# A change to a kernel

A Trainium2 kernel in raw Bass. Each change is traced through the code before it is run; then its result is given, and at the end why.

## The inputs

From the reference program:

~~~python
D_MODEL = 1024
BATCH = 1
SEQ = 256
DEPTH = 2
N_EVEN = (DEPTH + 1) // 2
N_ODD = DEPTH // 2
EPS = 1e-6
CONF_WIDTH = D_MODEL // 2
CONF_KERNEL = 31
LRU_WIDTH = D_MODEL // 2
LRU_HEADS = 8
LRU_HEAD_DIM = LRU_WIDTH // LRU_HEADS
LRU_CONV = 4
LRU_C = 8.0
AB_IN = 2 * CONF_WIDTH + 2 * LRU_WIDTH
AB_OUT = CONF_WIDTH + LRU_WIDTH
ML_HEADS = 8
ML_V_DIM = D_MODEL
ML_HEAD_V = ML_V_DIM // ML_HEADS
ML_HEAD_QK = ML_HEAD_V // 2
ML_QK_DIM = ML_HEADS * ML_HEAD_QK
ML_CHUNK = 64
ML_IN = 2 * ML_QK_DIM + 2 * ML_V_DIM + 2 * ML_HEADS
D_FF = int(math.ceil(8 * D_MODEL / 3 / 256)) * 256
GRID_W = 64
CTX_LEN = 256
N_Q_HEADS = 8
N_KV_HEADS = 2
GQA_GROUP = N_Q_HEADS // N_KV_HEADS
HEAD_DIM = 64
WINDOW = 128
ATT_BLOCK = 128
ROPE_BASE = 10000.0
Q_DIM = N_Q_HEADS * HEAD_DIM
KV_DIM = N_KV_HEADS * HEAD_DIM
SG_GROUPS = 8
SG_HEAD = 64
SG_WIDTH = SG_GROUPS * SG_HEAD
SG_CHUNK = 128
EVEN_IN = Q_DIM + 2 * KV_DIM + 2 * SG_WIDTH
EVEN_MIX = Q_DIM + SG_WIDTH
CONV_WIDTH = D_MODEL
def setup_inputs(seed=0):
    out = dict(first_inputs(seed))
    for name, value in second_inputs(seed + 1).items():
        if name != "x":
            out[name + "_2"] = value
    return out
def setup_inputs(seed=0):
    import zlib
    import numpy as np
    out = dict(_drawn_inputs(seed))
    spreads = {}
    factors = {'lru_b_a': 8.0,
     'lru_b_x': 8.0,
     'ctx_2': 6.314,
     'c_ctx_2': 2.826,
     'b_ada_2': 2.928,
     'g_norm2_2': 3.016,
     'attn_sink_2': 8.0,
     'g_sgu_2': 6.092,
     'b_spatial_2': 6.629,
     'b_router_group_2': 8.0,
     'b_router_expert_2': 8.0}
    for name, (base, spread) in spreads.items():
        noise = np.random.default_rng([zlib.crc32(name.encode()), seed]).standard_normal(out[name].shape)
        drawn = base * np.exp(spread * noise) if base else spread * noise
        out[name] = __import__('jax').numpy.asarray(drawn.astype(out[name].dtype))
    for name, factor in factors.items():
        out[name] = (out[name] * factor).astype(out[name].dtype)
    return out
~~~

## The kernel

This version passes the check below. Parts that the changes do not touch are left out, as marked.

~~~python
from contextlib import ExitStack
import concourse.bass as bass
from concourse import mybir
F32 = mybir.dt.float32
ALU = mybir.AluOpType
ACT = mybir.ActivationFunctionType
AX = mybir.AxisListType.X
P = 128
D = 1024
KT = D // P
T = 256
TT = T // P
DFF = 2816
FT = DFF // P
CH = 512
# ... lines 16 to 20 left out
HTL = HALF // P
CK = 31
LK = 4
QUAD = 32
ROUNDS = 8
GROUPS = 4
CPAD = ROUNDS * GROUPS + T
RPAD = LK - 1 + T
REP = CPAD - GROUPS
# ... lines 30 to 32 left out
TURNING = 8
# ... lines 34 to 63 left out
VEC_SIZES = [("pre_mix_g", 16), ("post_mix_g", 16), ("pre_ffn_g", 16), ("post_ffn_g", 16), ("ab_b_in", 16),
             ("conf_w", 4 * GROUPS * ROUNDS), ("conf_b", 4), ("ln_g", 4), ("ln_b", 4), ("lru_w", 4 * LK), ("lru_b", 4),
# ... lines 66 to 73 left out
CONST_SIZES = [("ident", P), ("below", P), ("iota", P), ("stack", QUAD), ("fold", NLOG), ("gate_fold", 16), ("cos", T), ("sin", T), ("perm", 5 * P), ("tri", T), ("mask", TT * P)]
# ... lines 75 to 89 left out
SPARE_SIZES = [("mixer_con", NCON - KEPT), ("misc", SELS), ("spatial", HEADS * P), ("gates_of_lru", 2 * HTL * P), ("spread_rows", HALF + HEADS),
               ("gate_w", KT * QUAD), ("spatial_b", T), ("const_logit", 2 * NLOG), ("const_row", 2 * NLOG)]
# ... lines 92 to 116 left out
def build(nc, a, out):
    with ExitStack() as ctx:
# ... lines 119 to 154 left out
        hot = sb("hot", [P, 2 * QUAD])
# ... lines 156 to 160 left out
        def one_hot(n, width):
            return hot[:, QUAD - 1 - n:QUAD - 1 - n + width]
# ... lines 163 to 187 left out
        cpad = region(0, HTL, CPAD)
        rpad = region(1152, HTL, RPAD)
# ... lines 190 to 193 left out
        lru_taps = region(6284, HTL * GROUPS, QUAD)
        rate = region(6284, HTL, T)
        rep_rec = region(7536, HTL * GROUPS, T)
        rep_glu = region(7536, HTL * GROUPS, REP)
# ... lines 198 to 200 left out
        conf_taps = ring[:, TAPS_SLOT, :].rearrange("p (n c) -> p n c", c=QUAD)
# ... lines 202 to 313 left out
        consts_loaded = sem("consts_loaded")
# ... lines 315 to 323 left out
        taps_spread = sem("rec_then_glu_spread")
        out_stored = sem("out_stored")
        names = ("start_act ada_raw ada_summed ada_rows squares roots x_ready x_added h_ready u_ready scaled sq_sum summed pool_step glu_gate glu "
                 "rec_in gelu_in lru_conv ada_made lru_gate lam_ready h_scaled x_squares lru_powers lru_mixed lru_taps_made tiles_convolved ln_mean "
# ... lines 328 to 334 left out
        S = {n: sem(n) for n in names}
# ... lines 336 to 339 left out
        def chunk(src, nk=KT, cols=CH):
# ... lines 341 to 346 left out
        pair_chunks = []
        def pair_chunk(i):
            pair_chunks.append(len(chunks))
# ... lines 350 to 369 left out
                two = {}
                for c in (1, 0):
                    two[c] = len(chunks)
                    chunk(a["w_ff_down"][l, s, c, :, 0:2 * n, :], nk=2 * n)
                down_chunks[l].append((two[0], two[1]))
                for i in ADA_IN_DOWN[l][s]:
                    ada_chunk(i)
        ffn_chunks(0)
        for c in range(6):
            chunk(a["ml_w_in"][c])
            if c in (1, 3):
                pair_chunk(PAIRS[1][c // 2])
        for c in range(2):
            chunk(a["ml_w_out"][c])
        ffn_chunks(1)
        chunk(a["w_even_kv"], cols=256)
        for c in (0, 2, 1):
            chunk(a["w_even"][c])
        for c in range(2):
            chunk(a["w_even_out"][c])
        unused = len(chunks)
        chunk(None)
        moe_first = [len(chunks)]
        for n in range(3 * NEXP):
            chunk(None)
        for c in (2, 4, 3, 5, 0, 1):
            chunk(a["w_odd"][c])
        for c in range(2):
            chunk(a["w_odd_out"][c])
        moe_first.append(len(chunks))
        for n in range(3 * NEXP):
            chunk(None)
        released = {}
        seam_rows = (HTL + 2 * HTL, 4, KT - 3 + 2 * 3)
        final_squares = 5 * KT + 4 + sum(seam_rows)
        def matrices(place, last):
            return [(i, w) for i in range(last + 1) for w in range(3) if place_of(w, i)[0] == place]
        def loads_of(place, half, last, last_w=2):
            of_place = [i for i, w in matrices(place, last) if i < last or w <= last_w]
            in_quarters = int(place == half == 0 and len(of_place) > 1)
            kept_apart = int(place == place_of(2, 0)[0] and half == 1)
            return len([i for i in of_place if not (half and i in WHOLE)]) + in_quarters - kept_apart
        def arrivals(n):
            for first in moe_first:
                if 0 <= n - first < 3 * NEXP:
                    place, half = (n - first) % RING // 2, (n - first) % 2
                    return int((n - first) // RING < loads_of(place, half, NEXP // 2 - 1))
            return n != unused
        def landed(n):
            return 16 * sum(arrivals(m) for m in range(n % RING, n + 1, RING))
        def place_of(w, i):
            if isinstance(i, int) and i < TURNING:
                return (3 * i + w) % PLACES, (3 * i + w) // PLACES
            return w, i - TURNING + 3 * TURNING // PLACES
        def spare_dmas(i, half):
            return 2 if half and i not in WHOLE else 1
        SPARE_DMAS = [sum(spare_dmas(i, half) for i, _ in matrices(RING // 2, TURNING - 1)) for half in range(2)]
        ADA_COPIES = (4, 2)
        PAIR_COPIES = 2
        made_by = 0
        for l in range(2):
            for n in pair_chunks[2 * l:2 * l + 2]:
                made_by += 2
                released[n] = (S["ada_made"], made_by)
            for n in ada_chunks[l]:
                made_by += 1
                released[n] = (S["ada_made"], made_by)
        def unit(l, c):
            return UNITS * l + c - FAST.start
        def slice_unit(l, s):
            return UNITS * l + len(FAST) + s
        def product_done(u, name):
            s = u % UNITS - len(FAST)
            order = ORDERS["gate" if s < 0 else "last" if s == len(DOWN_SLICES) - 1 else "down"]
            return QUARTERS * u + order.index(name) + 1
        def seeds_before(l, c):
            return (4 * len(FAST) + 1) * l + 4 * (c - FAST.start)
        def joins_before(l, c):
            return (len(FAST) + 4) * l + c - FAST.start
        def tokens_by(l, s=-1):
# ... lines 450 to 455 stand in the diff
        gate_bank = []
        router_bank = []
        block = ctx.enter_context(nc.Block())
        @block.tensor
        def _(pe):
            turn = Turns(pe)
            freed = {}
            owner = [None] * 8
            state = {"chunk": 0, "bank": 0, "stat": 0}
            mm = nc.tensor.matmul
            def open_bank(b):
                if owner[b] is not None:
                    pe.wait_ge(*owner[b])
            def close_bank(b, last, full, free, reads=1):
                turn.give(last, full)
                bank_of[full].append(b)
                freed[free] = freed.get(free, 0) + reads
                owner[b] = (free, freed[free])
            def next_bank():
                state["bank"] = (state["bank"] + 1) % 4
                open_bank(state["bank"])
                return state["bank"]
            def stat_bank():
                state["stat"] ^= 1
                open_bank(4 + state["stat"])
                return 4 + state["stat"]
            def next_chunk(n=None):
                if n is None:
                    while state["chunk"] in pair_chunks:
                        state["chunk"] += 1
                    n = state["chunk"]
                    state["chunk"] += 1
                pe.wait_ge(slot_loaded[n % RING], landed(n))
                _, nk, cols = chunks[n]
                return n, ring[:, n % RING, 0:nk * cols].rearrange("p (k c) -> p k c", k=nk)
            def release(n, full):
                released[n] = (full, turn.given[full])
            def product(w, m, rhs, full, free, ready=None, nready=KT, b=None, midway=None, halves=None):
                if b is None:
                    b = next_bank()
                else:
                    open_bank(b)
                nk = rhs.shape[1]
                for i in range(nk):
                    if ready is not None and i < nready:
                        turn.take(ready)
                    if midway is not None and i == KT // 2:
                        midway()
                    k = i
                    if halves is not None:
                        k = (i + KT // 2) % KT
                        turn.take(halves[i // (KT // 2)])
                    last = mm(ps[:, b, 0:T], w[:, k, m * P:(m + 1) * P], rhs[:, k, :],
                              start=(i == 0), stop=(i == nk - 1))
                close_bank(b, last, full, free)
                return b
            def dense(rhs, full, free, ready=None, nready=KT, spare=False):
                n, w = next_chunk()
                for m in range(w.shape[2] // P):
                    product(w, m, rhs, full, free, ready, nready, 6 + m if spare and m < 2 else None)
                    ready = None
                release(n, full)
            def stats(n=KT):
                b = stat_bank()
                for k in range(n):
                    turn.take(S["squares"])
                    last = mm(ps[:, b, 0:T], ones[:], sq[:, k, :], start=(k == 0), stop=(k == n - 1))
                close_bank(b, last, tiles_act, S["roots"])
            def ada_group(i, rows, first=False, last=False):
                turn.take(S["ada_made"], len(rows))
                if first:
                    open_bank(7)
                for g, row in enumerate(rows):
                    done = mm(ps[QUAD * g:QUAD * g + QUAD, 7, :], one_hot(i, QUAD), row, start=first, stop=last,
                              skip_group_check=True)
                if last:
                    close_bank(7, done, tiles_act, S["ada_rows"])
                else:
                    turn.give(done, S["ada_summed"])
            def made_group(l, j):
                n = len(ADA_ROWS[l])
                rows = [made[:, q % MADE, :] for q in range(GROUPS * j, min(GROUPS * (j + 1), n))]
                ada_group(j + (l == 0), rows, l == 1 and j == 0, GROUPS * (j + 1) >= n)
# ... lines 539 to 592 left out
            def four_groups(b, j, taps_of, data_of, start, stop):
                for g in range(GROUPS):
                    last = mm(ps[QUAD * g:QUAD * g + QUAD, b, 0:T], taps_of(GROUPS * j + g), data_of(GROUPS * j + g),
                              start=start, stop=stop)
                return last
            def rec_conv():
                turn.take(S["lru_taps_made"])
                pe.wait_ge(taps_spread, 16 * GROUPS * GROUPS)
                for j in range(HTL):
                    b = next_bank()
                    close_bank(b, four_groups(b, j, lambda n: lru_taps[:, n, :], lambda n: rep_rec[:, n, :], True, True),
                               tiles_act, S["lru_conv"])
            n, w = next_chunk()
            for j in range(HTL):
                product(w, j, h, tiles_dve, S["glu"])
# ... lines 608 to 611 left out
            for j in range(HTL):
                turn.take(S["lru_conv"])
# ... lines 614 to 620 left out
            pe.wait_ge(taps_spread, 2 * 16 * GROUPS * GROUPS)
            for j in range(HTL):
                b = next_bank()
                for r in range(ROUNDS):
                    last = four_groups(b, j, lambda n: conf_taps[:, ROUNDS * n + r, :],
                                       lambda n: rep_glu[:, n, GROUPS * r:GROUPS * r + T], r == 0, r == ROUNDS - 1)
# ... lines 627 to 669 left out
            def project_norm(src, ready, nready):
                dense(src, tiles_act, S["proj_copied"], ready, nready)
# ... lines 672 to 808 left out
            def ffn(l):
                ready = S["h_ready"]
                for c in (0, 5):
# ... lines 812 to 816 left out
                    for m in range(wg.shape[2] // P):
                        if c:
                            gate_bank.append(product(wg, m, h, tiles_act, S["ffn_gate_read"]))
                        product(wu, m, h, tiles_dve, S["hidden"], ready, b=None if c else (6, 0, 2, 3)[m])
                        ready = None
# ... lines 822 to 844 left out
            for k in range(KT):
                at = QUAD * (k % GROUPS)
                last = mm(ps[at:at + QUAD, b, 0:T], gw[:, k, :], h[:, k, :], start=(k < GROUPS), stop=(k >= KT - GROUPS),
# ... lines 848 to 938 left out
            def even_values(src, t, at, ready=None):
                for k in range(KT):
                    if ready is not None:
                        turn.take(ready)
# ... lines 943 to 1082 left out
            def latent_project(src, l, halves=None, ready=None):
                rows = stat_bank()
                added = []
                def router_part():
# ... lines 1087 to 1090 left out
                    for i in (j - 1, j) if j % 2 else (j,):
                        for part, cols in enumerate((slice(NGRP, NLOG), slice(0, QUAD))):
                            at = 2 * QUAD * part + QUAD * (i % 2)
                            last = mm(ps[at:at + QUAD, rows, 0:T], rw[:, l, i, cols], x[:, i, :], start=(i < 2),
# ... lines 1095 to 1097 left out
                for c in range(2):
                    n, w = next_chunk()
                    for m in range(4):
                        b = product(w, m, src, tiles_dve, S["x_added"], None if added else ready, midway=router_part if added else None,
# ... lines 1102 to 1209 left out
            def half_arrived(first, w, i, half, moved=False):
# ... lines 1211 to 1220 left out
                if place == RING // 2:
                    done = moe_first.index(first) * SPARE_DMAS[half] + sum(spare_dmas(j, half) for j, _ in matrices(place, i))
                    pe.wait_ge(piece_loaded[1 + half], START_DMAS[1 + half] + 16 * done)
                elif half == 0 or not whole:
                    done = loads_of(place, half, i, w) if known else loads_of(place, half, TURNING - 1) + i - TURNING + 1
                    pe.wait_ge(slot_loaded[n % RING], landed(n) + 16 * done)
# ... lines 1227 to 1421 left out
            latent_project(cvo, 1, ready=S["mixed"])
# ... lines 1423 to 1439 left out
        def _(sp):
# ... lines 1441 to 1458 left out
            def load_experts(l):
# ... lines 1460 to 1481 left out
                def load_quarter(quarter):
                    place, _ = place_of(1, 1)
                    s = (first + 2 * place) % RING
                    dst, src = (t.rearrange("p (e c) -> p e c", e=2)[:, :, quarter * 2 * CH:(quarter + 1) * 2 * CH]
                                for t in (ring[:, s, :], weights[1][l, 1][:, 0:SLOT]))
                    sp.dma_start(dst, src).then_inc(slot_loaded[s], 16)
                def load_early_down(tiles):
                    for t in tiles:
                        sp.dma_start(early_down[t], weights[2][l, 0][:, SLOT + t * CH:SLOT + (t + 1) * CH].rearrange(
                            "p (k c) -> p k c", k=4)).then_inc(piece_loaded[0], 16)
                def load_last_half():
                    s = (first + RING - 1) % RING
                    for part in range(2):
                        dst, src = (t.rearrange("p (e c) -> p e c", e=2)[:, :, part * 2 * CH:(part + 1) * 2 * CH]
                                    for t in (ring[:, s, :], weights[2][l, NEXP // 2 - 1][:, SLOT:2 * SLOT]))
                        sp.dma_start(dst, src).then_inc(slot_loaded[s] if part else piece_loaded[0], 16)
                second_gate = weights[0][l, 1]
                for n in range(RING) if l else (0, 1, 5, 2, 3, 4):
                    sp.wait_ge(*released[first + n - RING])
                    if n < RING - 1:
                        load_half(n // 2, 0, n % 2)
                    else:
                        load_half(0, 2, 1)
                    if n == 2 + l:
                        load_early_down(range(3))
                    if n == 3 + l:
                        sp.dma_start(yt, weights[2][l, 0][:, SLOT + 6 * CH:2 * SLOT]).then_inc(piece_loaded[0], 16)
                    if n == 3:
                        sp.dma_start(spare[:, 0:SLOT], second_gate[:, 0:SLOT]).then_inc(piece_loaded[1], 16)
                        sp.dma_start(spare[:, SLOT:SLOT + HTL * CH], second_gate[:, SLOT:SLOT + HTL * CH]).then_inc(piece_loaded[2], 16)
                sp.wait_ge(*squares_read[l])
                load_early_down(range(3, 6))
                sp.dma_start(late_half, second_gate[:, SLOT + HTL * CH:2 * SLOT]).then_inc(piece_loaded[2], 16)
                sp.wait_ge(S["crowd_ready"], l + 1)
                most = sp.value_load(crowd[0:1, 0:1])
                def pairs(done):
                    for q in range(PLACES, 3 * TURNING + 3):
                        i, w = q // 3, q % 3
                        j = q - PLACES if i < TURNING else 3 * TURNING - PLACES + w
                        if i in WHOLE:
                            sp.wait_ge(*done(j % 3, j // 3, 1))
                            load_whole(w, i)
                            continue
                        for half in range(2):
                            if (i, w, half) == (2, 0, 1):
                                continue
                            if q == PLACES and half == 0:
                                for quarter in range(2):
                                    sp.wait_ge(*done(0, 0, 0, quarter))
                                    load_quarter(quarter)
                            else:
                                sp.wait_ge(*done(j % 3, j // 3, half))
                                load_half(w, i, half)
                    with sp.Fori(TURNING + 1, WHOLE.stop) as i:
                        for w in range(3):
                            sp.wait_ge(*done(w, i - 1, 1))
                            load_whole(w, i)
                    for i in range(WHOLE.stop, NEXP // 2):
                        for w in range(3):
                            for half in range(2):
                                sp.wait_ge(*done(w, i - 1, half))
                                if (i, w, half) == (NEXP // 2 - 1, 2, 1):
                                    load_last_half()
                                else:
                                    load_half(w, i, half)
                    for n in range(first + 3 * NEXP, min(first + 3 * NEXP + RING, len(chunks))):
                        sp.wait_ge(*done((n - first) % RING // 2, NEXP // 2 - 1, 1))
                        put(n)
                def pairs_of_all_tokens():
                    sp.wait_ge(e_["all_root"], 3 + 2 * KT)
                    sp.dma_start(moved_down, weights[2][l, 0][:, SLOT:2 * SLOT]).then_inc(e_["half_done"], 16)
                    freed = (e_["gate_full"], 8), (e_["up_full"], 8), (e_["down_done"], 2)
                    pairs(lambda w, i, half, quarter=0: (freed[w][0], freed[w][1] * (i + 1)))
                def pairs_of_gathered_tokens():
                    freed = (e_["gate_half"], e_["gate_full"]), (e_["up_half"], e_["up_full"]), (e_["half_done"], e_["down_done"])
                    pairs(lambda w, i, half, quarter=None: (freed[w][half], i + 1 if w or half else i + 2 if quarter is None else quarter + 1))
                with sp.If(most > CAP):
                    pairs_of_all_tokens()
                with sp.Else():
                    pairs_of_gathered_tokens()
            load(1)
            sp.dma_start(con[:], a["con"]).then_inc(consts_loaded, 16)
            sp.wait_ge(memsets, 10)
            for g in range(2):
# ... lines 1566 to 1586 stand in the diff
                    if n == max(down_chunks[l][-1]) + 6:
                        sp.wait_ge(S["quarter_product"], UNITS * QUARTERS * (l + 1))
                        sp.dma_start(spare[:, FRONT], a["spare_front"]).then_inc(consts_loaded, 16)
                        sp.dma_start(spare[:, BACK], a["spare_back"]).then_inc(consts_loaded, 16)
                        if l == 0:
                            sp.dma_start(v_rows, a["v_rows"]).then_inc(vec_loaded, 16)
            load_experts(0)
            for n in range(moe_first[0] + 3 * NEXP + RING, moe_first[1]):
                load(n)
            load_experts(1)
        @block.gpsimd
        def _(pool):
            for dst, value in ((ones[:], 1.0), (bd, 0.0), (cpad[:, :, 0:CK - 1], 0.0), (cpad[:, :, CK - 1 + T:CPAD], 0.0), (rpad[:, :, 0:LK - 1], 0.0),
                               (eps[:], EPS), (zeros[:], 0.0), (marks[:], 0.0), (hot[:], 0.0)):
                nc.gpsimd.memset(dst, value).then_inc(memsets, 1)
            pool.wait_ge(memsets, 9)
            nc.gpsimd.memset(hot[:, QUAD - 1:QUAD], 1.0).then_inc(memsets, 1)
            turn = Turns(pool)
            def sum_squares(square_of):
                turn.take(S["sq_sum"])
                for k in range(1, KT):
                    turn.take(S["sq_sum"])
                    if k > 1:
                        turn.own(S["pool_step"])
                    turn.give(nc.gpsimd.tensor_tensor(out=ssum, in0=square_of(0) if k == 1 else ssum, in1=square_of(k), op=ALU.add),
                              S["pool_step"] if k < KT - 1 else S["summed"])
            sum_squares(lambda k: sq[:, k, :])
            turn.skip(S["sq_sum"], sum(seam_rows))
            sum_squares(lambda k: context_squares[k % 2])
            for k in range(1, KT // 2):
                pool.wait_ge(S["sq_sum"], final_squares + k + 1)
                if k > 1:
                    turn.own(S["pool_step"])
                turn.give(nc.gpsimd.tensor_tensor(out=ssum, in0=sq[:, 0, :] if k == 1 else ssum, in1=sq[:, k, :], op=ALU.add),
                          S["pool_step"])
        @block.scalar
        def _(act):
            turn = Turns(act)
            where = iter(bank_of[tiles_act])
            def A(out_, in_, f, bias=0.0, scale=1.0, **kw):
                return nc.scalar.activation(out_, in_, f, bias=bias, scale=scale, **kw)
            def tile():
                turn.take(tiles_act)
                return ps[:, next(where), :]
            def squares(src, ready=None, n=KT, done=S["squares"]):
                for k in range(n):
                    if ready is not None:
                        turn.take(ready)
                    turn.give(A(sq[:, k, :], src[:, k, :], ACT.Square), done)
            def root_table():
                A(small[:, 63:64], eps[:], ACT.Sqrt)
            def norm_root(count, to=root, s=slice(0, T)):
                turn.give(A(to[:, s], tile()[:, 0:s.stop - s.start], ACT.Sqrt, bias=eps[:], scale=1.0 / count), S["roots"])
            def new_row(g, k, t):
                turn.take(S["x_ready"])
                turn.give(A(u[:, k, half(t)], x[:, k, half(t)], ACT.Identity, scale=g[:, k:k + 1]), S["u_ready"])
                turn.give(A(sq[:, k, half(t)], x[:, k, half(t)], ACT.Square), S["x_squares"])
            def project_out(rows, s=slice(0, T)):
                y, wide = tile(), s.stop - s.start
                for i, m in enumerate(rows):
                    part = y[:, i * wide:(i + 1) * wide]
                    turn.give(A(sq[:, m, s], part, ACT.Square), S["sq_sum"])
                    turn.give(A(h[:, m, s], part, ACT.Copy), S["proj_copied"])
            def seam(g, late):
                norm_root(D, s=half(0))
                for k in range(KT):
                    if k in late:
                        project_out(late[k], half(1))
                    new_row(g, k, 0)
                    if k == 4:
                        norm_root(D, s=half(1))
                for k in range(KT):
                    new_row(g, k, 1)
                    if k == 5:
                        norm_root(D, s=half(0))
                norm_root(D, s=half(1))
            def gain(name, l):
                return v(name)[:, 8 * l:8 * l + 8]
            def ada_sums():
                turn.give(A(ada_rows, tile(), ACT.Copy), S["ada_rows"])
            def ada_out(l, pairs, rest):
                rows = tile().rearrange("p (j g i) -> p i g j", j=CH // P, g=GROUPS)
                def put(dst, src, n):
                    turn.give(A(dst.rearrange("p (i g j) -> p i g j", i=n, j=CH // P), src, ACT.Copy), S["ada_raw"])
                if pairs:
                    for w in range(2):
                        put(ada[:, 0, 8 * l:8 * l + 8, w], rows[:, 0:1, w:GROUPS:2], 1)
                if rest:
                    i = 1 - l
                    put(ada[:, 0, 16:48, 0] if l == 0 else ada[:, 1, 12:44, 0], rows[:, i:i + 2], 2)
                    put(ada[:, 1, 0:12, 0] if l == 0 else ada[:, 1, 44:48, 0], rows[:, i + 2:i + 3, 0:1 if l else 3], 1)
            for i, (k, end) in enumerate(zip(START, START[1:] + (KT,))):
                if i == 1:
                    act.wait_ge(first_gains, 16)
                if i == 2:
                    act.wait_ge(piece_loaded[0], START_DMAS[0])
                act.dma_start(x[:, k:end, :], a["x"][:, k:end, :]).then_inc(piece_loaded[i], 16)
            act.wait_ge(memsets, 10)
            for k in range(KT):
                if k in START:
                    act.wait_ge(piece_loaded[START.index(k)], START_DMAS[START.index(k)])
                turn.give(A(sq[:, k, :], x[:, k, :], ACT.Square), S["sq_sum"])
            root_table()
            act.wait_ge(vec_loaded, 16)
            norm_root(D)
            turn.give(A(silu_c[:], v("c").rearrange("p (a b) -> p a b", b=2), ACT.Sigmoid), S["start_act"])
            turn.take(S["lam_ready"])
            turn.give(A(lamt[:, 4:8], lamt[:, 0:4], ACT.Exp, scale=-1.0), achain)
            turn.own(achain)
            turn.give(A(lamt[:, 8:12], lamt[:, 4:8], ACT.Ln, bias=1.0), S["start_act"])
            b_in = v("ab_b_in")
            for j in range(HTL):
                turn.take(S["scaled"])
                turn.give(A(rpad[:, j, LK - 1:], rpad[:, j, LK - 1:], ACT.Identity, bias=b_in[:, 12 + j:13 + j]),
                          S["rec_in"])
            for j in range(HTL):
# ... lines 1703 to 1708 stand in the diff
                turn.give(A(gin[:, j, :], tile()[:, 0:T], ACT.Identity, bias=b_in[:, 8 + j:9 + j]), S["gelu_in"])
            turn.take(S["lam_ready"])
            turn.own(S["lru_gate"])
            for j in range(HTL):
                turn.give(A(rate[:, j, :], th[:, j, :], ACT.Exp, scale=lamt[:, 24 + j:25 + j]), S["lru_powers"])
            turn.own(S["lru_powers"])
            for j in range(HTL):
                turn.give(A(th[:, j, :], th[:, j, :], ACT.Tanh, scale=lamt[:, 16 + j:17 + j]), achain)
            turn.own(achain)
            turn.give(A(den_a, th, ACT.Sqrt), S["lru_powers"])
            turn.own(S["gelu_in"])
            turn.give(A(gin[:], gin[:], ACT.Gelu_apprx_tanh), S["lru_powers"])
            for j in range(HTL):
                turn.give(A(cv[:, j, :], tile()[:, 0:T], ACT.Identity, bias=v("conf_b")[:, j:j + 1]),
                          S["tiles_convolved"])
            squares(cv, S["ln_ready"], HTL)
            norm_root(HALF)
            for j in range(HTL):
                turn.take(S["ln_ready"])
                turn.give(A(sgate[:, j, :], cv[:, j, :], ACT.Sigmoid), S["ln_sigmoid"])
            def project_norm():
                root_table()
                for m in range(KT):
                    if m > HTL:
                        project_out((m,), half(0))
                    else:
                        project_out((m,))
            def down_rows(l, name, m, t, copy_first=False):
                act.wait_ge(S["quarter_product"], product_done(slice_unit(l, 2), name))
                y = ps[:, DOWN_BANKS[name], :].rearrange("p (m t) -> p m t", m=4)
                if copy_first:
                    turn.give(A(h[:, m:m + 4, half(t)], y, ACT.Copy), S["proj_copied"])
                turn.give(A(sq[:, m:m + 4, half(t)], y, ACT.Square), S["sq_sum"])
                if not copy_first:
                    turn.give(A(h[:, m:m + 4, half(t)], y, ACT.Copy), S["proj_copied"])
            def down_out(l):
                root_table()
                act.wait_ge(S["quarter_product"], product_done(slice_unit(l, 2), "P1"))
                turn.give(A(first_sums, ps[:, DOWN_BANKS["P1"], :], ACT.Copy), S["seeded"])
                ada_sums()
                down_rows(l, "P2", 0, 0)
                ada_out(l, l == 0, True)
                down_rows(l, "P4", 4, 0)
                if l:
                    down_rows(l, "P5", 4, 1, copy_first=True)
                    down_rows(l, "P3", 0, 1)
                    norm_root(D)
            def down_seam(g):
                norm_root(D, s=half(0))
                down_rows(0, "P5", 4, 1, copy_first=True)
                for k in range(KT):
                    new_row(g, k, 0)
                    if k == 1:
                        down_rows(0, "P3", 0, 1)
                    if k == 5:
                        norm_root(D, s=half(1))
                for k in range(KT):
                    new_row(g, k, 1)
                    if k == 5:
                        norm_root(D, s=half(0))
                norm_root(D, s=half(1))
            def halves_norm():
                root_table()
                for m in (0, 2):
                    project_out((m, m + 1))
                for m in (4, 6):
                    project_out((m, m + 1), half(0))
            def ffn(l):
                seam(gain("pre_ffn_g", l), {0: (5,), 1: (6,), 3: (7,)} if l else {0: (4, 5), 1: (6, 7)})
                for m in range(HTL):
                    turn.take(S["scaled"])
                    turn.give(A(u[:, m, :], first_gates[:, m, :], ACT.Sigmoid), S["ffn_sig"])
                if l:
                    ada_sums()
                    ada_out(l, True, False)
                for c in FAST:
                    quarters(l, c)
                    if l and c == FAST.start + 1:
                        act.dma_start(hc[:], a["ctx"]).then_inc(vec_loaded, 16)
                act.wait_ge(S["quarter_read"], 12 * (l + 1))
# ... lines 1789 to 1920 left out
            def final_norm():
                root_table()
                squares(x, S["x_added"], done=S["sq_sum"])
                turn.give(A(final_root, tile()[:, 0:TT], ACT.Sqrt, bias=eps[:], scale=1.0 / D), S["roots"])
            def experts(l):
# ... lines 1926 to 1941 left out
                def rows_in(n, dst, done):
                    for b in range(2):
                        act.wait_ge(e_["gathered"], 2 * n + b + 1)
                        for k in range(4 * b, 4 * b + 4):
                            last = A(dst[:, k, :], ps[:, 3 - b, (k % 4) * PAIR:(k % 4 + 1) * PAIR], ACT.Identity,
                                     scale=scale_g[:, 2 + 2 * l, k:k + 1], bias=ada[:, l, 24 + k, 0:1])
                        last.then_inc(done, 1)
# ... lines 1949 to 2006 left out
        def _(dve):
# ... lines 2008 to 2104 left out
            scaled_tiles(rpad[:, :, LK - 1:])
# ... lines 2106 to 2125 left out
            def pair_part(l, i, part):
                ada_part(pair_chunks[2 * l + i], part, pair_rows[2 * i:2 * i + 2])
            def ada_make(l, q, part):
                if part == 0 and q >= MADE and (q - MADE) % GROUPS == 0:
                    turn.take(S["ada_summed"])
                ada_part(ada_chunks[l][q], part, [made[:, q % MADE, :]])
            def make_taps(dst, w):
                n = w.shape[1]
                return V.tensor_tensor(dst, cst("stack").unsqueeze(1).to_broadcast([P, n, QUAD]),
                                       w.unsqueeze(2).to_broadcast([P, n, QUAD]), ALU.mult)
            dve.wait_ge(consts_loaded, 16 * 5)
            turn.give(make_taps(lru_taps, v("lru_w")), S["lru_taps_made"])
            for j in range(HTL):
                at = slice(j * GROUPS * ROUNDS, (j + 1) * GROUPS * ROUNDS)
                make_taps(conf_taps[:, at, :], v("conf_w")[:, at]).then_inc(slot_loaded[TAPS_SLOT], 4)
            b_in = v("ab_b_in")
            for j in range(HTL):
                turn.take(S["glu_gate"])
                step(stt(cpad[:, j, CK - 1:CK - 1 + T], tile()[:, 0:T], b_in[:, j:j + 1], sgate[:, j, :], ALU.add, ALU.mult),
                     S["glu"])
            pair_part(0, 0, 0)
            pair_part(0, 0, 1)
            turn.take(S["lru_conv"], HTL)
# ... lines 2149 to 2531 left out
            def running_max(dst, values, n):
                step(V.tensor_tensor_scan(dst[:].rearrange("p a b -> p (a b)"), restart[n][:].rearrange("p a b -> p (a b)"),
                                          values[:].rearrange("p a b -> p (a b)"), 0.0, ALU.add, ALU.max))
            def first_largest(dst, running, op):
                n = running.shape[-1]
                step(V.tensor_tensor(reached[:, :, 1:n + 1], running, running[:, :, n - 1:n].to_broadcast([P, TT, n]), ALU.is_ge))
                return V.tensor_tensor(dst, reached[:, :, 1:n + 1], reached[:, :, 0:n], op)
# ... lines 2539 to 2787 left out
def shape_constants():
# ... lines 2789 to 2818 left out
    for r in range(2 * QUAD):
        fold[r, NGRP + r % QUAD] = 1
        if r % QUAD < NGRP:
            fold[2 * QUAD + r, r % QUAD] = 1
    put("fold", fold)
    put("gate_fold", np.tile(np.eye(QUAD, 16, dtype=f32), (GROUPS, 1)))
    put("stack", np.tile(np.eye(QUAD, dtype=f32), (GROUPS, 1)))
# ... lines 2826 to 2830 left out
def kernel(**inputs):
# ... lines 2832 to 2868 left out
    parts = dict(
# ... lines 2870 to 2872 left out
        conf_w=np.ascontiguousarray(np.pad(g["conf_conv_w"][0], ((0, 1), (0, 0))).reshape(
            ROUNDS, GROUPS, HTL, GROUPS, QUAD).transpose(1, 4, 2, 3, 0)).reshape(P, -1),
        conf_b=features(g["conf_conv_b"]), ln_g=features(g["conf_ln_g"]), ln_b=features(g["conf_ln_b"]),
        lru_w=np.ascontiguousarray(g["lru_conv_w"][0].reshape(GROUPS, HTL, GROUPS, QUAD).transpose(0, 3, 1, 2)
# ... lines 2877 to 2901 left out
    put("gate_w", np.pad(g["ml_w_in"][0][:, 3072:], ((0, 0), (0, QUAD - 16))).reshape(KT, P, QUAD).transpose(1, 0, 2))
# ... lines 2903 to 2915 left out
~~~

## The check

Each version is built for the chip and then run in the instruction-level simulator with its race detector on. The run must end, and the outputs must be finite and agree with the reference within bounds. A version can fail by a data race, a semaphore race, a deadlock, NaN or inf, wrong values, a read of memory that it has not written, or a refusal by the build. The simulator fills memory that was never written with NaN and refuses most reads of bytes that still belong to an earlier tile.

## Change 1, to the kernel above

~~~diff
--- before.py
+++ after.py
@@ -450,6 +450,12 @@
             return 4 * (len(DOWN_SLICES) + 1) * l + 4 * (s + 1)
         def masks_by(pair):
             return 2 + 2 * pair if isinstance(pair, int) and pair <= BLOCKS else pair + 2 + BLOCKS
+        def spread_groups(issuer, dst, src, n, ready, done):
+            issuer.wait_ge(ready, HTL)
+            for s in range(GROUPS):
+                for g in range(GROUPS):
+                    issuer.dma_start(dst[QUAD * s:QUAD * s + QUAD].rearrange("p (j g) t -> p j g t", g=GROUPS)[:, :, g, :],
+                                     src[QUAD * g:QUAD * g + QUAD, :, s:s + n]).then_inc(done, 16)
         bank_of = {tiles_act: [], tiles_dve: []}
         h_count = []
         squares_read = []
@@ -1566,21 +1572,13 @@
                 for half in range(2):
                     sp.dma_start(bd[64 * half:64 * half + 64, g, :, 64 * half:64 * half + 64],
                                  a["lru_w"][g, half]).then_inc(consts_loaded, 16)
-            def spread_groups(dst, src, n, ready, done):
-                sp.wait_ge(ready, HTL)
-                for s in range(GROUPS):
-                    for g in range(GROUPS):
-                        sp.dma_start(dst[QUAD * s:QUAD * s + QUAD].rearrange("p (j g) t -> p j g t", g=GROUPS)[:, :, g, :],
-                                     src[QUAD * g:QUAD * g + QUAD, :, s:s + n]).then_inc(done, 16)
             for n in range(2, moe_first[0]):
                 if n in (TAPS_SLOT, unused):
                     continue
                 if n == TAPS_SLOT - 1:
-                    spread_groups(rep_rec, rpad, T, S["rec_in"], taps_spread)
-                if n == pair_chunks[1]:
-                    sp.wait_ge(S["lru_conv"], HTL)
-                    spread_groups(rep_glu, cpad, REP, S["glu"], taps_spread)
+                    spread_groups(sp, rep_rec, rpad, T, S["rec_in"], taps_spread)
                 if n == second_out:
+                    sp.wait_ge(S["lru_taps_made"], 1)
                     sp.dma_start(rw[:], a["router_w"]).then_inc(consts_loaded, 16)
                 load(n)
                 for l in range(2):
@@ -1703,6 +1701,7 @@
                 turn.give(A(sgate[:, j, :], tile()[:, 0:T], ACT.Sigmoid, bias=b_in[:, 4 + j:5 + j]), S["glu_gate"])
             for j in range(HTL):
                 turn.give(A(xr[:, j, :], tile()[:, 0:T], ACT.Identity, bias=v("lru_b")[:, j:j + 1]), S["lru_conv"])
+            spread_groups(act, rep_glu, cpad, REP, S["glu"], taps_spread)
             for j in range(HTL):
                 turn.give(A(th[:, j, :], tile()[:, 0:T], ACT.Sigmoid, bias=v("b_a")[:, j:j + 1]), S["lru_gate"])
                 turn.give(A(bx[:, j, :], tile()[:, 0:T], ACT.Sigmoid, bias=v("b_x")[:, j:j + 1]), S["lru_gate"])
~~~

### Trace

1. Hunks in order.
 - Hunk 1 defines `spread_groups(issuer, dst, src, n, ready, done)` in `build`, beside `masks_by`.
 - Hunk 2 removes the SP-local `spread_groups`. The `rep_rec` call gets `sp` as issuer. The block at `n == pair_chunks[1]` goes, with its wait `S["lru_conv"] >= HTL` and the `rep_glu` spread. `sp.wait_ge(S["lru_taps_made"], 1)` is added before the `rw` DMA on `consts_loaded`.
 - Hunk 3 issues the `rep_glu` spread from ACT, after the `xr` loop and before the `th`/`bx` loop. It touches `cpad`, `rep_glu`, `S["glu"]` and `taps_spread`.

2. Names and shapes. The function is defined before `block = ctx.enter_context(nc.Block())`, and both engine bodies close over it. `act` is the handle that already issues `act.dma_start(x[:, k:end, :], ...)`, so ACT is a legal issuer here. HTL = 512/128 = 4. CPAD = 8*4+256 = 288, REP = 284.
 - First trip s=0, g=0: dst is partitions 0..31 of `rep_glu`, viewed [32, 4, 284] at group 0; src is `cpad[0:32, :, 0:284]`.
 - Middle trip s=1, g=2: dst is partitions 32..63, group 2; src is `cpad[64:96, :, 1:285]`.
 - Last trip s=3, g=3: dst is partitions 96..127, group 3; src is `cpad[96:128, :, 3:287]`, and 287 <= 288.
 Partitions come from dim 0 on both sides. The 16 DMAs add 256, as before.

3. Is `cpad` fully written before ACT's DMA reads it? The centre is written by DVE's `step(stt(cpad[:, j, CK - 1:CK - 1 + T], ...), S["glu"])` for j = 0..3. The spread begins with `issuer.wait_ge(ready, HTL)`, that is `glu >= 4`, the same threshold SP used. The borders come from GpSimd memsets, columns 0..29 and 286..287. ACT executed `act.wait_ge(memsets, 10)` before its first square. The tenth increment is the `hot` memset issued behind `pool.wait_ge(memsets, 9)`, so nine earlier memsets have completed. Both writers are ordered.

4. Does the new DMA overwrite `rep_rec` while the PE still reads it? Both views start at region 7536: `rep_rec` spans 16*256 = 4096 elements and `rep_glu` 16*284 = 4544. The removed SP wait on `lru_conv` used to order this. The readers are the matmuls of `rec_conv`, closed by `close_bank(b, four_groups(...), tiles_act, S["lru_conv"])`: one increment of `tiles_act` per j, on the last of the four matmuls. ACT's `xr` loop calls `tile()` for j = 0..3, and each call does `turn.take(tiles_act)`. That wait stands in ACT's own stream ahead of the DMA, so the DMA cannot issue until the fourth bank's last matmul has completed. The Trainium skill's TensorE page states that matmuls start and complete in program order, so the last increment of a bank covers its three siblings.
 This order does not need the ACTIVATEs themselves to have finished. That matters, because a DMA behind an ACTIVATE on one queue is not held for that ACTIVATE's completion.

5. What can the unfinished last `xr` ACTIVATE share with the DMA? It reads a PSUM bank and writes `xr[:, 3, :]`. The DMA reads `cpad` and writes `rep_glu`. The lines placing `xr` are left out. DVE does `turn.take(S["lru_conv"], HTL)` after the `glu` loop, in line with a later read of `xr`. In the old order the spread ran after `xr` was complete, so an overlap would have destroyed `xr` there and given wrong values in a version that passes. They are therefore disjoint.

6. Can `taps_spread >= 256` be met by a mix of SP and ACT increments? The PE waits `16 * GROUPS * GROUPS` = 256 in `rec_conv`, then 512 before the long convolution. SP's 16 DMAs give exactly 256. ACT's 16 issue only after the `tiles_act` increments of `rec_conv`, which follow the PE's wait for 256. By then every SP DMA has posted its full 16. No ACT increment can help the first wait, and the second needs all 32 DMAs, the full total that the skill's DMA page requires for landed data. Having two issuers adds nothing here.

7. Could ACT block for ever on `glu >= 4`? DVE's glu loop takes `glu_gate`, which ACT gave in the `sgate` loop before the `xr` loop. It needs `tiles_dve`, from the PE's `product(w, j, h, tiles_dve, S["glu"])`, which stands ahead of the PE's `turn.take(S["lru_conv"])` loop. DVE's earlier printed waits are `consts_loaded >= 80` and its `scaled_tiles(rpad...)` work, whose outcome ACT already consumed for `rec_in`. The printed glu statements contain nothing ACT gives after the new spot; DVE's own `take(lru_conv, HTL)` comes after glu. On the PE side, the wait for 512 is met by ACT's DMAs, which need only steps 3 and 4. PE lines 608-611 and 614-620 are left out; the printed ones show no cycle.

8. The removed SP waits. SP now runs on without `lru_conv >= 4` and `glu >= 4`. Ring loads and the `rw` DMA follow. The body of `load` is left out; in `load_experts` the printed form is `sp.wait_ge(*released[first + n - RING])`, and `released` is built per chunk from the reader's semaphore, so a slot's reuse has its own guard apart from the removed waits. The `spare` DMAs wait for `quarter_product`, far later.

9. The `rw` DMA does `.then_inc(consts_loaded, 16)`. Without the removed waits, could it fill DVE's `dve.wait_ge(consts_loaded, 16 * 5)` while one of the first five is in flight? The five are `con` plus four `bd` DMAs, 5*16 = 80. The added `sp.wait_ge(S["lru_taps_made"], 1)` is met only by `turn.give(make_taps(lru_taps, ...), S["lru_taps_made"])`, which DVE issues after that wait. So all five have posted when `rw` starts, and 80 is reached by them alone. Any wait for 80 on another engine is covered by the same fact. A wait for 96 needs `rw` itself.

10. Does the added SP wait hang? At `TAPS_SLOT - 1` SP has already waited for `rec_in >= 4`, and ACT's `rec_in` takes DVE's `scaled`. DVE then needs `consts_loaded`, whose DMAs SP issued before the loop. The place of `second_out` is left out; it names a second output chunk, after the input chunks. No later SP load is needed by the printed DVE lines up to `make_taps`.
 Whether the bytes of `rw` had an earlier user is in left-out lines; nothing printed names one.

11. Later writers of `cpad` or `rep_glu`: the PE's 512 wait still covers every spread DMA before the convolution, and `cv` and what follows come through `tiles_act` after it. ACT itself writes `th`, `bx`, `gin` and then `rate` at 6284 (4*256 = 1024, ending at 7308, below 7536), so `rate` misses the DMA's destination. The placements of `th`, `bx` and `gin` are unprinted, but SP's old spread also ran alongside those writes.

12. Weighing. No fault was found. The riskiest new access is ACT's DMA writing `rep_glu` over `rep_rec`; it is closed by the four `turn.take(tiles_act)` waits ahead of it in ACT's stream. The lost ordering of `consts_loaded` is restored by the `lru_taps_made` wait. What remains is the unseen placement of `rw` and the unseen body of `load`. The forecast is a pass.

Verdict before the run: it passes the check (chance of passing: 88 in 100).

### Result

The version passed the check. It also gave the right result on a Trainium2 chip.

## Why change 1 passed

A near version failed with a semaphore race:

~~~text
SemaphoreRace: SP (I-11474) increments semaphore 100:consts_loaded from 80 to 96 and is not ordered after DVE (I-13898)'s wait for it >= 80, which can be met by SP (I-11444) (incremented it to 16), SP (I-11446) (incremented it to 32), SP (I-11447) (incremented it to 48), SP (I-11448) (incremented it to 64), SP (I-11449) (incremented it to 80) and also by SP (I-11446) (incremented it to 32), SP (I-11447) (incremented it to 48), SP (I-11448) (incremented it to 64), SP (I-11449) (incremented it to 80) and this update: on hardware the wait may pass after either.
~~~

From that version to this one:

~~~diff
--- before.py
+++ after.py
@@ -1579,4 +1579,5 @@
                     spread_groups(sp, rep_rec, rpad, T, S["rec_in"], taps_spread)
                 if n == second_out:
+                    sp.wait_ge(S["lru_taps_made"], 1)
                     sp.dma_start(rw[:], a["router_w"]).then_inc(consts_loaded, 16)
                 load(n)
~~~

The easiest place to break was `consts_loaded`. DVE runs `dve.wait_ge(consts_loaded, 16 * 5)` before `make_taps`; the five intended DMAs are `con` and four `bd` pieces, 80 in all. SP's `rw` DMA adds 16 to the same semaphore.

The removed block held SP at `sp.wait_ge(S["lru_conv"], HTL)`, and `lru_conv` is given only after `rec_conv`, which takes `lru_taps_made`, which DVE gives after its wait for 80. Deleting that block deleted the order.

The line that restores it is `sp.wait_ge(S["lru_taps_made"], 1)`: the increment comes from the `make_taps(lru_taps, ...)` that follows DVE's wait.

The near version lacks only this line. Its message names the pair: SP (I-11474), raising `consts_loaded` from 80 to 96, is not ordered after DVE (I-13898)'s wait for 80. It lists the other way to 80: the updates of I-11446, I-11447, I-11448 and I-11449 with this one, leaving out I-11444. In issue order I-11444 is likely the `con` DMA, so on a chip DVE could read constants not yet landed (not run). The rule is in the message and agrees with the skill's DMA page: completion is not FIFO per issuing engine.

The moved spread stays right through four `turn.take(tiles_act)` waits ahead of it on ACT.

The trace in hindsight. The forecast was right, and step 9 decided it: it found the lost order on `consts_loaded` and the added wait that closes it; the near version's message confirms that race.

In step 11 the count for `rate` holds: `cpad = region(0, HTL, CPAD)` spans 4*288 = 1152 and `rpad` starts at 1152, in line with `region` offsets that count elements. Steps 2, 3, 4 and 6 recount correctly: 288, 284, 4096, 4544, 256 and 512.

Step 5 inferred that `xr` is disjoint from `rep_glu` from the passing order, its placement being left out. Steps 8 and 10 rested on the unprinted body of `load` and place of `second_out`; step 11 on the unseen `th`, `bx` and `gin`. The pass settles these doubts for the simulator; the chip run gave the right result.

To carry over. When a block with waits is moved to another engine, check each later DMA increment left on the old engine: if it raises a semaphore that another engine tests against an intermediate total, some remaining order, such as a wait, must place it after that test or after the increments that the test counts.
